# A change to a kernel

A Trainium2 kernel in raw Bass. Each change is traced through the code before it is run; then its result is given, and at the end why.

## The inputs

From the reference program:

~~~python
D_MODEL = 1024
BATCH = 1
SEQ = 256
DEPTH = 1
DEC_BATCH = 1
DEC_SEQ = 1024
PAST_LEN = 512
GRID_W = 64
HEAD_DIM = 128
N_HEADS = D_MODEL // HEAD_DIM
N_KV_HEADS = N_HEADS // 4
Q_BLOCK = 128
ROPE_THETA = 10000.0
ATTN_W = N_HEADS * HEAD_DIM
KV_W = N_KV_HEADS * HEAD_DIM
POOL_WINDOWS = (2, 4, 8, 16)
POOL_GROUPS = len(POOL_WINDOWS)
POOL_W = D_MODEL // 2
POOL_GC = POOL_W // POOL_GROUPS
IN_W = ATTN_W + 2 * KV_W + POOL_W + 2 * D_MODEL
N_EXP_GROUPS = 4
EXP_PER_GROUP = 4
N_EXPERTS = N_EXP_GROUPS * EXP_PER_GROUP
TOP_K = 2
D_EXPERT = 256
EPS = 1e-6
kernel_name = "hybrid_diffusion_prefix_gqa_pool_hiermoe_step"
_drawn_inputs = setup_inputs
def setup_inputs(seed: int = 0) -> dict:
    key = jax.random.key(seed)
    ks = jax.random.split(key, 26)
    f32 = jnp.float32
    nrm = lambda k, shape, s: jax.random.normal(k, shape, f32) * s
    return {
        'x_prompt': nrm(ks[0], (BATCH, SEQ, D_MODEL), 1.0),
        'x_sample': nrm(ks[1], (DEC_BATCH, DEC_SEQ, D_MODEL), 1.0),
        'cache_k': nrm(ks[2], (DEC_BATCH, DEPTH, PAST_LEN, N_KV_HEADS, HEAD_DIM), 1.0),
        'cache_v': nrm(ks[3], (DEC_BATCH, DEPTH, PAST_LEN, N_KV_HEADS, HEAD_DIM), 1.0),
        'c': nrm(ks[4], (DEC_BATCH, D_MODEL), 1.0),
        'c_ctx': nrm(ks[5], (D_MODEL,), 1.0),
        'norm1_g': 1.0 + nrm(ks[6], (DEPTH, D_MODEL), 0.02),
        'norm2_g': 1.0 + nrm(ks[7], (DEPTH, D_MODEL), 0.02),
        'w_ada': nrm(ks[8], (DEPTH, D_MODEL, 6 * D_MODEL), 0.5 * D_MODEL ** -0.5),
        'b_ada': nrm(ks[9], (DEPTH, 6 * D_MODEL), 0.02),
        'w_in': nrm(ks[10], (DEPTH, D_MODEL, IN_W), D_MODEL ** -0.5),
        'q_norm_g': 1.0 + nrm(ks[11], (DEPTH, HEAD_DIM), 0.02),
        'k_norm_g': 1.0 + nrm(ks[12], (DEPTH, HEAD_DIM), 0.02),
        'w_pool': nrm(ks[13], (DEPTH, POOL_GROUPS, POOL_GC, POOL_GC), POOL_GC ** -0.5),
        'pool_scale': 1.0 + nrm(ks[14], (DEPTH, POOL_W), 0.02),
        'w_branch_a': nrm(ks[15], (DEPTH, ATTN_W, D_MODEL), ATTN_W ** -0.5),
        'w_branch_b': nrm(ks[16], (DEPTH, POOL_W, D_MODEL), POOL_W ** -0.5),
        'w_out': nrm(ks[17], (DEPTH, D_MODEL, D_MODEL), D_MODEL ** -0.5),
        'w_router_group': nrm(ks[18], (DEPTH, D_MODEL, N_EXP_GROUPS), D_MODEL ** -0.5),
        'w_router_expert': nrm(ks[19], (DEPTH, D_MODEL, N_EXPERTS), D_MODEL ** -0.5),
        'w_exp_gate': nrm(ks[20], (DEPTH, N_EXPERTS, D_MODEL, D_EXPERT), D_MODEL ** -0.5),
        'w_exp_up': nrm(ks[21], (DEPTH, N_EXPERTS, D_MODEL, D_EXPERT), D_MODEL ** -0.5),
        'w_exp_down': nrm(ks[22], (DEPTH, N_EXPERTS, D_EXPERT, D_MODEL), D_EXPERT ** -0.5),
        'final_norm_g': 1.0 + nrm(ks[23], (D_MODEL,), 0.02),
    }
def setup_inputs(seed=0):
    import zlib
    import numpy as np
    out = dict(_drawn_inputs(seed))
    spreads = {}
    factors = {'cache_k': 8.0,
     'cache_v': 8.0,
     'norm1_g': 2.887,
     'norm2_g': 5.567,
     'q_norm_g': 8.0,
     'k_norm_g': 3.092,
     'pool_scale': 8.0,
     'final_norm_g': 2.902}
    for name, (base, spread) in spreads.items():
        noise = np.random.default_rng([zlib.crc32(name.encode()), seed]).standard_normal(out[name].shape)
        drawn = base * np.exp(spread * noise) if base else spread * noise
        out[name] = __import__('jax').numpy.asarray(drawn.astype(out[name].dtype))
    for name, factor in factors.items():
        out[name] = (out[name] * factor).astype(out[name].dtype)
    return out
~~~

## The kernel

This version passes the check below. Parts that the changes do not touch are left out, as marked.

~~~python
from collections import namedtuple
from contextlib import ExitStack
import numpy as np
import concourse.bass as bass
from concourse import mybir
ALU = mybir.AluOpType
ACT = mybir.ActivationFunctionType
AX = mybir.AxisListType
F32 = mybir.dt.float32
F32R = mybir.dt.float32r
I32 = mybir.dt.int32
P = 128
D = 1024
CTX, LAT, PAST = 256, 1024, 512
TOK = CTX + LAT
TILES = TOK // P
CTX_TILES = CTX // P
# ... lines 18 to 23 left out
EG, EPG, NE, FE = 4, 4, 16, 256
# ... lines 25 to 36 left out
HOME, T = 2, 80
FILLS = -(-TOK // T)
HOMES = HOME * NE
WHOLE = float(3 << 22)
SPARE = max(min(k * -(-(TOK - HOME * T) // T), (2 * TOK - (HOME * T - T + 1) * k) // T) for k in range(1, NE + 1))
SLOTS = HOMES + SPARE
# ... lines 43 to 46 left out
    def step(self, ins):
        ins.then_inc(self.sem, 1)
        self.n += 1
        self.eng.wait_ge(self.sem, self.extra + self.n)
# ... lines 51 to 55 left out
def build(nc, io, last_block=99):
    with ExitStack() as ctx:
        base = (nc.sbuf_base + 31) // 32 * 32
        def at(name, shape, dt, off):
            return nc.alloc_sbuf_tensor_at(name, shape, dt, offset=base + off)
# ... lines 61 to 65 left out
        KB = 1024
        RA, RHL, RKV, RW, RS, RC = 0, 40 * KB, 120 * KB, 176 * KB, 200 * KB, 205 * KB
        psum = ctx.enter_context(nc.psum_tensor("psum", [P, 4096], F32))
# ... lines 69 to 172 left out
        with nc.Block() as block:
            @block.sync
            def _(sp):
# ... lines 176 to 191 left out
                def load_w(n):
                    sp.wait_ge(s["w_lo1"], n)
                    sp.dma_start(w_raw[:], io["w_in"][bass.ds(n, 1)].rearrange("o p k n -> p (o k) n")).then_inc(s["w_in0"], 16)
                def load_ada(n, j):
# ... lines 196 to 199 left out
                    sp.dma_start(adaT[j][:], io["w_adaT"][bass.ds(2 * n + j - 8, 1)].rearrange("o p m k -> p (o m) k")).then_inc(s[f"ada_in{j}"], 16)
# ... lines 201 to 216 left out
                def store_gate(i, j):
                    sp.wait_ge(s[f"gate_r{j}"], i + 1)
                    sp.dma_start(io["gates"][bass.ds(2 * i + j, 1)].rearrange("o p n -> p (o n)"), gst[j][:]).then_inc(s[f"gate_st{j}"], 16)
# ... lines 220 to 598 left out
            def _(pool):
                def split(n, j):
                    pool.wait_ge(s[f"w_hi{j}"], n + 1)
                    nc.gpsimd.tensor_tensor(w_lo[j][:], w_raw[:, :, j * P:(j + 1) * P], w_hi[j][:], ALU.subtract).then_inc(s[f"w_lo{j}"], 1)
# ... lines 603 to 617 left out
                def k_low(j):
                    pool.wait_ge(s["k_hi"], j + 1)
                    nc.gpsimd.tensor_tensor(kT_lo[:, j, 0:TOK], kraw[j][:], kT_hi[:, j, 0:TOK], ALU.subtract).then_inc(s["k_lo"], 1)
# ... lines 621 to 628 left out
                def short_split(z):
# ... lines 630 to 637 left out
                    nc.gpsimd.tensor_tensor(sq_lo[:], q, sq_hi[:], ALU.subtract).then_inc(s["s_q"], 1)
                for z in range(SHORTS + 1):
                    short_split(z)
                    if z == 0:
                        pool.wait_ge(s["cache_hi"], 1)
                        nc.gpsimd.tensor_tensor(kT_lo[:, :, TOK:KEYS], kc_raw[:], kT_hi[:, :, TOK:KEYS], ALU.subtract).then_inc(s["cache_lo"], 1)
            @block.vector
            def _(dve):
# ... lines 646 to 691 left out
                def low(k):
                    dve.wait_ge(s["h_hi_r"], k + 1)
                    nc.vector.tensor_tensor(h_lo[:, k, :], h_full[:, k, :], h_hi[:, k, :], ALU.subtract).then_inc(s["h_lo_r"], 1)
                def first_split(j):
                    dve.wait_ge(s[f"w_hi{j}"], 1)
                    nc.vector.tensor_tensor(w_lo[j][:], w_raw[:, :, j * P:(j + 1) * P], w_hi[j][:], ALU.subtract).then_inc(s[f"w_lo{j}"], 1)
# ... lines 698 to 833 left out
                def short_norm(z):
                    dve.wait_ge(s["s_exped"], GRP * (z + 1))
                    own.step(nc.vector.reciprocal(short_inv[:], short_sum[:]))
                    nc.vector.tensor_tensor(sprob[:], sprob[:], short_inv[:].unsqueeze(2).broadcast_to([P, GRP, CTX]), ALU.mult).then_inc(s["s_normed"], 1)
# ... lines 838 to 887 left out
        gt2_row = [at(f"gt2_row{q}", [P, KC, P], F32, RA + (16 + 4 * q) * KB) for q in range(2)]
# ... lines 889 to 938 left out
        def over_units(eng, prologue, step, epilogue, own=None, per=0, merge_weights=lambda: None):
# ... lines 940 to 963 left out
        def routed(name, shape, dt=F32):
# ... lines 965 to 969 left out
        def early_routed(name, shape, dt=F32):
# ... lines 971 to 978 left out
        either = early_routed("either", [P, TILES, NE], F32R)
# ... lines 980 to 983 left out
        hotT = early_routed("hotT", [P, 2, TILES, HOMES], F32R)
        assert e_at[0] <= RHL
        hot_e = [at(f"hot_e{c}", [P, EARLY, T], F32R, RHL + (40 + 8 * c) * KB) for c in range(2)]
        full = at("full", [P, TILES, NE], F32, RHL + 51 * KB)
# ... lines 988 to 997 left out
        above = routed("above", [P, 2, TILES, HOMES])
        hotB = routed("hotB", [P, 2 * TILES, T], F32R)
        hotW = routed("hotW", [P, 2 * TILES, 2, HOMES], F32R)
        above_s = at("above_s", [P, 2 * TILES, SPARE], F32, RA)
        hotT_s = at("hotT_s", [P, 2 * TILES, SPARE], F32R, RA + 3 * KB)
        hotW_s = at("hotW_s", [P, 2 * TILES, 2, SPARE], F32R, RA + 6 * KB)
        w_hi_top = routed("w_hi_top", [P, 2 * TILES], F32R)
        w_lo_top = routed("w_lo_top", [P, 2 * TILES])
        id_sum = routed("id_sum", [P, HOMES])
        trash = routed("trash", [P, HOMES])
        assert r_at[0] <= RC
        k_at = [RHL + 56 * KB]
        def kept(name, shape, dt):
            k_at[0] += (4 * int(np.prod(shape[1:])) + 31) // 32 * 32
            return at(name, shape, dt, k_at[0] - (4 * int(np.prod(shape[1:])) + 31) // 32 * 32)
        ids = kept("ids", [P, SLOTS], I32)
        wrow = kept("wrow", [P, SPARE], I32)
        n_spare = kept("n_spare", [P, 1], I32)
        out_ids = kept("out_ids", [P, SLOTS], I32)
        w_slot = kept("w_slot", [P, SLOTS], F32)
        w_top = kept("w_top", [P, 2, TILES], F32)
        chosen = kept("chosen", [P, 2, TILES, NE], F32)
# ... lines 1020 to 1027 stand in the diff
        for n, w in ROUTE_TABLES:
            tabs[n] = route[:, o:o + w]
            o += w
        for n in "g_max e_sum e_dif e_w mask ranks onehot ids_ps weights_ps rows dve_c".split():
            s["r_" + n] = sem("b4_" + n)
        gu_raw = [at(f"gu_raw{q}", [P, 2, KC, 2 * P], F32, RA + 16 * q * KB) for q in range(2)]
        gu_lo = [at(f"gu_lo{q}", [P, 2, KC, 2 * P], F32R, RA + 16 * q * KB) for q in range(2)]
        gu_hi = [at(f"gu_hi{q}", [P, 2, KC, 2 * P], F32R, RKV + 16 * q * KB) for q in range(2)]
        dn_hi = [at(f"dn_hi{q}", [P, 2, D], F32R, RKV + (32 + 8 * q) * KB) for q in range(2)]
        dn_raw = [at(f"dn_raw{q}", [P, 2, D], F32, RKV + (48 + 8 * q) * KB) for q in range(2)]
        dn_lo = [at(f"dn_lo{q}", [P, 2, D], F32R, RKV + (48 + 8 * q) * KB) for q in range(2)]
# ... lines 1039 to 1047 stand in the diff
        hid_lo = [at(f"hid_lo{q}", [P, 2, 2 * T], F32R, (RW + 22 * KB, RS)[q]) for q in range(2)]
        x_s = at("x_s", [P, KC, T], F32, RW + 8 * KB)
        sig_s, hid_s = (at(n, [P, 2, P], F32, RHL + o * KB) for n, o in (("sig_s", 48), ("hid_s", 49)))
        hidT_s = at("hidT_s", [P, 2, T], F32, RHL + 50 * KB)
        x_row = [kept(f"x_row{j}", [P, 1], I32) for j in range(2)]
        y_row = [kept(f"y_row{j}", [P, 1], I32) for j in range(2)]
# ... lines 1054 to 1059 stand in the diff
            return psum[:, o:o + 1024].rearrange("p (b n) -> p b n", n=512)[:, :, 0:4 * T].rearrange("p b (k t) -> p b k t", t=T)
        x_turned = turned_at(XT_PS)
# ... lines 1062 to 1070 left out
        def over_experts(eng, step, own=None, per=0):
# ... lines 1072 to 1082 left out
        def later(e, n):
            return not isinstance(e, int) or e >= n
        def more(e, n):
            return not isinstance(e, int) or e + n < NE
# ... lines 1087 to 1095 left out
        BY_PE = (0, 1, 2, 3, 4, 6, 8)
        BY_DVE = [t for t in range(TILES) if t not in BY_PE]
        def total(t):
            return psum[:, 1024 * (t % 4):1024 * (t % 4) + D]
# ... lines 1100 to 1103 left out
        with nc.Block() as block:
            @block.sync
            def _(sp):
# ... lines 1107 to 1204 left out
                def load_gu(e, q, c):
                    sp.wait_ge(s["e_gu"], 2 * e + c - 3)
                    sp.dma_start(gu_raw[q][:, c], w_gu[bass.ds(e, 1), :, c].rearrange("o p k n -> p (o k) n")).then_inc(s[f"e_gu_in{q}{c}"], 16)
                def load_dn(e, q):
                    sp.wait_ge(s["e_down"], 2 * e - 2)
                    sp.dma_start(dn_raw[q][:], w_dn[bass.ds(e, 1)].rearrange("o p k n -> p (o k) n")).then_inc(s[f"e_dn_in{q}"], 16)
                def step(e, q):
                    if more(e, 2):
                        load_gu(e + 2, q, 0)
                        load_gu(e + 2, q, 1)
                    if later(e, 1) and more(e, 1):
                        load_dn(e + 1, 1 - q)
# ... lines 1217 to 1221 left out
                for q in range(2):
                    sp.dma_start(gt2_row[q][:], row_of("gt2", q)).then_inc(s["f_rows"], 16)
# ... lines 1224 to 1232 left out
            def _(pool):
                def split(x, w=None):
# ... lines 1235 to 1247 left out
                    nc.gpsimd.tensor_tensor(q_lo[x.par][:], q, q_hi[x.par][:], ALU.subtract).then_inc(s["a_q_lo_r"], 1)
                def step(w, x, n, second=False):
                    if n is not None:
                        split(n, w)
# ... lines 1252 to 1256 left out
                for j in range(2):
                    pool.wait_ge(s["r_rows"], j + 1)
                    pass_wait(pool)
                    nc.gpsimd.indirect_dma_start(xg[j][0:T, :], None, io["h2d"], bass.IndirectOffsetOnAxis(x_row[j][0:T, :], 0)).then_inc(s[f"e_xg{j}"], 16)
                own = Tally(pool, s["e_pool_c"])
                def load_x(e, r):
                    pool.wait_ge(s["e_turned"], 2 * e + r - 1)
                    pass_wait(pool)
                    own.step(nc.gpsimd.tensor_copy(x_row[r][0:T, :], (out_ids if later(e, 2) else ids)[0:T, bass.ds(2 * e + r, 1)]))
                    pass_wait(pool)
                    nc.gpsimd.indirect_dma_start(xg[r][0:T, :], None, io["h2d"], bass.IndirectOffsetOnAxis(x_row[r][0:T, :], 0),
                                                 bounds_check=TOK - 1, oob_is_err=False).then_inc(s[f"e_xg{r}"], 16)
                def add_y(e, r):
                    pool.wait_ge(s["e_y"], 2 * e + r + 1)
                    own.step(nc.gpsimd.tensor_copy(y_row[r][0:T, :], out_ids[0:T, bass.ds(2 * e + r, 1)]))
                    pass_wait(pool)
                    nc.gpsimd.indirect_dma_start(io["y_sum"], bass.IndirectOffsetOnAxis(y_row[r][0:T, :], 0), yst[r][0:T, :], None,
                                                 compute_op=ALU.add).then_inc(s[f"e_y_st{r}"], 16)
                def step(e, q):
                    if more(e, 2):
                        load_x(e + 2, 0)
                        load_x(e + 2, 1)
                    if later(e, 1):
                        add_y(e - 1, 0)
                        add_y(e - 1, 1)
                pool.wait_ge(s["a_fill"], 16 * (TILES + 3))
                pool.wait_ge(s["r_rows"], 4)
# ... lines 1284 to 1292 stand in the diff
                    nc.gpsimd.dma_start(route[:], io["route"]).then_inc(s["o_in"], 16)
                    pool.wait_ge(s["r_rows"], 6)
                    with pool.Fori(0, SPARE) as i:
                        own.enter(i, 3)
                        pass_wait(pool)
                        own.step(nc.gpsimd.tensor_copy(x_row[0][0:T, :], ids[0:T, bass.ds(i + HOMES, 1)]))
                        own.step(nc.gpsimd.tensor_copy(x_row[1][:], wrow[:, bass.ds(i, 1)]))
                        for dst, rows, index in ((xg[0][0:T, :], io["h2d"], x_row[0][0:T, :]),
# ... lines 1301 to 1303 left out
                            nc.gpsimd.indirect_dma_start(dst, None, rows, bass.IndirectOffsetOnAxis(index, 0)).then_inc(s["o_in"], 16)
                        own.step(nc.gpsimd.tensor_copy(y_row[0][0:T, :], out_ids[0:T, bass.ds(i + HOMES, 1)]))
                        pool.wait_ge(s["o_y"], i + 1)
                        pass_wait(pool)
                        nc.gpsimd.indirect_dma_start(io["y_sum"], bass.IndirectOffsetOnAxis(y_row[0][0:T, :], 0), yst[0][0:T, :], None,
# ... lines 1309 to 1315 left out
            def _(pe):
                def head(x, g):
# ... lines 1318 to 1324 left out
                    elif g == 1:
                        pe.wait_ge(s["c_gate1"], 1)
                    elif g:
# ... lines 1328 to 1338 left out
                def values(x, c):
                    b, g = c % 3, c // 3
                    m, last = uses(x, g), c == x.keys // P - 1
# ... lines 1342 to 1378 left out
                def step(w, x, n, second=False):
                    for g in range(GRP):
                        block_(w, g)
                        if g < GRP - 1:
                            head(x, g + 1)
                    if n is not None:
                        head(n, 0)
                    tail(w)
# ... lines 1387 to 1523 left out
                def slot_weights(c):
                    pe.wait_ge(s["r_onehot"], 4)
                    for t in range(TILES):
                        hot = hot_e[c][:, t, :] if t < EARLY else hot_l[:, c, t - EARLY, :]
                        mm = pe.matmul(psum[0:T, WEIGHTS:WEIGHTS + 2 * HOMES], hot, hotW[:, c * TILES + t, :, :].rearrange("p n s -> p (n s)"),
# ... lines 1529 to 1531 left out
                def turn(e, r):
                    pe.wait_ge(s[f"e_xg{r}"], 16 * e + 16)
                    if at_start(e, 1):
                        if e:
                            pe.wait_ge(s["e_x_lo"], r + 1)
                        elif r:
# ... lines 1538 to 1540 left out
                    dst = turned_at(Y_PS if at_start(e, r) else XT_PS)
# ... lines 1542 to 1544 left out
                def gate_up(e, q, c):
# ... lines 1546 to 1548 left out
                    if later(e, 1):
                        pe.wait_ge(s["e_gu_s"], 2 * e + c - 1)
                    elif c == 0:
# ... lines 1552 to 1563 left out
                def down(e, q, r):
                    pe.wait_ge(s["e_dn_hi"], e + 1)
# ... lines 1566 to 1575 stand in the diff
                            for c in range(2):
                                mm = pe.matmul(psum[0:T, o + 512 * h:o + 512 * (h + 1)], x[q][:, c, r * T:(r + 1) * T], w[q][:, c, 512 * h:512 * (h + 1)],
                                               start=(n == 0 and c == 0), stop=(n == 2 and c == 1))
                    mm.then_inc(s["e_down"], 1)
                def step(e, q):
                    if later(e, 2) and more(e, 1):
                        turn(e + 1, 0)
                    gate_up(e, q, 0)
                    if not later(e, 2):
                        turn(e + 1, 0)
                    if later(e, 1):
                        down(e - 1, 1 - q, 0)
                    if more(e, 1):
                        turn(e + 1, 1)
                    gate_up(e, q, 1)
                    if later(e, 1):
                        down(e - 1, 1 - q, 1)
# ... lines 1593 to 1596 left out
                over_experts(pe, step)
                down(NE - 1, 1, 0)
# ... lines 1599 to 1605 stand in the diff
                        mm = pe.matmul(psum[0:T, WEIGHTS:WEIGHTS + 2 * SPARE], hotB[:, c, :], hotW_s[:, c, :, :].rearrange("p n s -> p (n s)"),
                                       start=(c == 0), stop=(c == 2 * TILES - 1))
                    mm.then_inc(s["r_ids_ps"], 1)
                    with pe.Fori(0, SPARE) as i:
# ... lines 1610 to 1623 left out
                        for h in range(2):
                            for c in range(2):
                                mm = pe.matmul(psum[0:T, Y_PS + 512 * h:Y_PS + 512 * (h + 1)], hidT_s[:, c, :], dn_raw[0][:, c, 512 * h:512 * (h + 1)],
# ... lines 1627 to 1629 left out
                def residual(t):
                    if t >= 4:
                        pe.wait_ge(s["f_normed"], t - 3)
                    if t in BY_DVE:
# ... lines 1634 to 1667 stand in the diff
            def _(act):
                def head(x, g):
# ... lines 1670 to 1687 left out
                def step(w, x, n, second=False):
                    for g in range(GRP):
                        high(w, 3 * g + 1)
                        high(w, 3 * g + 2)
                        if g < GRP - 1:
                            high(w, 3 * g + 3)
                            head(x, g + 1)
                        if second:
                            v_high(1, g)
                    row(w)
                    if n is not None:
                        head(n, 0)
                    high(x, 0)
# ... lines 1701 to 1782 left out
                def x_high(e, q, r):
                    act.wait_ge(s["e_turned"], 2 * e + r + 1)
                    if later(e, 2):
                        act.wait_ge(s["e_gu"], 2 * e - 2)
                    nc.scalar.copy(xT[q][:, :, r * T:(r + 1) * T].rearrange("p (b k) t -> p b k t", b=2),
                                   turned_at(Y_PS if at_start(e, r) else XT_PS)).then_inc(s["e_x_hi"], 1)
# ... lines 1789 to 1794 left out
                def from_low(e, c):
                    act.wait_ge(s["e_gu"], 2 * e + c + 1)
                    if later(e, 1):
                        act.wait_ge(s["e_gu_s"], 2 * e + c - 1)
                    nc.scalar.copy(gu_x[c][:], products(c)[:, :, 2 * T:4 * T]).then_inc(s["e_gu_x"], 1)
                def sigmoid(e, c):
                    act.wait_ge(s["e_gu_s"], 2 * e + c + 1)
                    if later(e, 1):
                        act.wait_ge(s["e_hid"], 2 * e + c - 1)
                    nc.scalar.activation(sig[c][:], gu_s[c][:, 0, :], ACT.Sigmoid).then_inc(s["e_sig"], 1)
                def hidden_high(e, q, c):
                    act.wait_ge(s["e_hid"], 2 * e + c + 1)
                    if later(e, 2):
                        act.wait_ge(s["e_down"], 2 * e - 2)
                    nc.scalar.copy(hid_hi[q][:, c, :], hid[c][:]).then_inc(s["e_hid_hi"], 1)
                def y_out(e, r):
# ... lines 1811 to 1817 stand in the diff
                    if more(e, 1):
                        gu_high(e + 1, 1 - q, 0)
                    from_low(e, 0)
                    if not later(e, 1):
                        x_high(1, 1, 0)
                        x_high(1, 1, 1)
                    sigmoid(e, 0)
                    hidden_high(e, q, 0)
                    if later(e, 1):
                        y_out(e - 1, 0)
                        if more(e, 1):
                            x_high(e + 1, 1 - q, 1)
                    if more(e, 1):
                        gu_high(e + 1, 1 - q, 1)
                    dn_high(e, q)
                    from_low(e, 1)
                    sigmoid(e, 1)
                    hidden_high(e, q, 1)
                    if later(e, 1):
                        y_out(e - 1, 1)
# ... lines 1838 to 1843 stand in the diff
                        act.wait_ge(s["o_turned"], i + 1)
                        nc.scalar.copy(x_s[:].rearrange("p (b k) t -> p b k t", b=2), x_turned).then_inc(s["o_xT"], 1)
# ... lines 1846 to 1850 left out
                        nc.scalar.mul(yst[0][0:T, :], psum[0:T, Y_PS:Y_PS + D], w_slot[0:T, bass.ds(i + HOMES, 1)]).then_inc(s["o_y"], 1)
# ... lines 1852 to 1855 left out
                for t in range(TILES):
                    act.wait_ge(s["f_sum"], t + 1)
                    nc.scalar.activation(junk[t % 2][:], total(t), ACT.Square, accum_out=ssq[:, t:t + 1]).then_inc(s["f_sq"], 1)
# ... lines 1859 to 1862 left out
            def _(dve):
# ... lines 1864 to 1875 left out
                def low(x, c):
                    b, g = c % 3, c // 3
                    dve.wait_ge(s[f"a_t_hi{b}"], uses(x, g) + 1)
                    nc.vector.tensor_tensor(pT_lo[b][g % 2][:], psum[:, TP + 512 * b:TP + 512 * b + 512], pT_hi[b][g % 2][:],
                                            ALU.subtract).then_inc(s[f"a_t_lo{b}"], 1)
# ... lines 1881 to 1890 left out
                def v_low(kv, g):
                    v = split_rows(kv, g)
                    dve.wait_ge(s["a_v_hi"], GRP * kv + g + 1)
                    nc.vector.tensor_tensor(v_lo[v], vals[v], v_hi[v], ALU.subtract).then_inc(s["a_v_lo"], 1)
                def step(w, x, n, second=False):
                    for g in range(GRP):
                        low(w, 3 * g + 1)
                        if g < GRP - 1:
                            head(x, g + 1)
                        elif n is not None:
                            head(n, 0)
                        low(w, 3 * g + 2)
                        if g < GRP - 1:
                            low(w, 3 * g + 3)
                        if second:
                            v_low(1, g)
                    inverse_sums(x)
                    out(w)
                    low(x, 0)
# ... lines 1910 to 1918 left out
                def pool_low(k):
                    dve.wait_ge(s["m_pl_hi"], k + 1)
                    nc.vector.tensor_tensor(pool_lo[:, k, :], pool_raw[k][:], pool_hi[:, k, :], ALU.subtract).then_inc(s["m_pl_lo"], 1)
# ... lines 1922 to 1929 left out
                def merge_weights():
                    for q in range(2):
                        dve.wait_ge(s["m_b_hi"], q + 1)
                        nc.vector.tensor_tensor(wb_lo[q][:], wb_raw[q][:], wb_hi[q][:], ALU.subtract).then_inc(s["m_b_lo"], 1)
# ... lines 1934 to 1942 left out
                def h_low(c):
                    dve.wait_ge(s["m_at_hi"], c + 1)
                    tt(h_lo[:, c, :], qT[:, c, :], h_hi[:, c, :], ALU.subtract).then_inc(s["m_at_lo"], 1)
                def b_low(n):
                    dve.wait_ge(s["m_b_hi"], n + 1)
                    tt(wb_lo[n % 4][:], wb_raw[n % 4][:], wb_hi[n % 4][:], ALU.subtract).then_inc(s["m_b_lo"], 1)
                def a_low(n):
                    dve.wait_ge(s["m_a_hi"], n + 1)
                    tt(wa_lo[n % 2][:], wa_raw[n % 2][:], wa_hi[n % 2][:], ALU.subtract).then_inc(s["m_a_lo"], 1)
# ... lines 1952 to 1964 left out
                def wo_low(k):
                    dve.wait_ge(s["m_wo_hi"], k + 1)
                    tt(wo_lo[k][:], wo_raw[k][:], wo_hi[k][:], ALU.subtract).then_inc(s["m_wo_lo"], 1)
# ... lines 1968 to 1981 left out
                def low(t, n, ks=slice(0, KC)):
                    dve.wait_ge(s["m_mh"], n)
                    tt(ml[t % 2][:, ks, :], merged[:, ks, t * P:(t + 1) * P], mh[t % 2][:, ks, :], ALU.subtract).then_inc(s["m_ml"], 1)
# ... lines 1985 to 2111 left out
                own.step(nc.vector.tensor_copy(id_sum[0:T, :], psum[0:T, IDS:IDS + HOMES]))
                dve.sem_inc(s["r_rows"], 1)
                def split_weights():
                    own.step(nc.vector.tensor_copy(w_hi_top[:], w_top[:].rearrange("p c t -> p (c t)")))
                    own.step(tt(w_lo_top[:], w_top[:].rearrange("p c t -> p (c t)"), w_hi_top[:], ALU.subtract))
                split_weights()
                for c in range(2):
                    own.step(tt(halves(above[:])[:, c, :, 1, :], chosen[:, c], full[:], ALU.mult))
                    own.step(tt(halves(above[:])[:, c, :, 0, :], chosen[:, c], halves(above[:])[:, c, :, 1, :], ALU.subtract))
                ab = [P, 2 * TILES, HOMES]
                above_ = above[:].rearrange("p c t n -> p (c t) n")
                own.step(tt(hotW[:, :, 0, :], above_, w_hi_top[:].unsqueeze(2).broadcast_to(ab), ALU.mult))
                tt(hotW[:, :, 1, :], above_, w_lo_top[:].unsqueeze(2).broadcast_to(ab), ALU.mult).then_inc(s["r_onehot"], 1)
                own.step(ts(ids[0:T, 0:HOMES], id_sum[0:T, :], -1.0, 0.0, ALU.add, ALU.max))
# ... lines 2126 to 2130 left out
                own.step(nc.vector.scalar_tensor_tensor(trash[0:T, :], id_sum[0:T, :], 0.0, tabs["trash"][0:T, 0:HOMES], ALU.is_equal, ALU.mult))
                own.step(nc.vector.scalar_tensor_tensor(out_ids[0:T, 0:HOMES], id_sum[0:T, :], -1.0, trash[0:T, :], ALU.add, ALU.add))
                def slot_table():
                    own.step(tt(fills[:], count[:].unsqueeze(2).broadcast_to([P, NE, FILLS]),
                                tabs["tile0"].unsqueeze(1).broadcast_to([P, NE, FILLS]), ALU.is_gt))
                    own.step(nc.vector.reduce_sum(n_tiles[:], fills[:], AX.X))
                    own.step(tt(sums[:], tabs["upto"].rearrange("p (e f) -> p e f", f=NE), n_tiles[:].unsqueeze(1).broadcast_to([P, NE, NE]), ALU.mult))
# ... lines 2138 to 2140 left out
                    own.step(nc.vector.tensor_copy(w_slot[0:T, 0:HOMES], psum[0:T, WEIGHTS:WEIGHTS + HOMES]))
                    own.step(tt(w_slot[0:T, 0:HOMES], w_slot[0:T, 0:HOMES], psum[0:T, WEIGHTS + HOMES:WEIGHTS + 2 * HOMES], ALU.add))
                    dve.sem_inc(s["r_rows"], 1)
# ... lines 2144 to 2164 stand in the diff
                    hi, lo = (xT[q][:, :, (r + d) * T:(r + d + 1) * T].rearrange("p (b k) t -> p b k t", b=2) for d in (0, 2))
                    tt(lo, turned_at(Y_PS if at_start(e, r) else XT_PS), hi, ALU.subtract).then_inc(s["e_x_lo"], 1)
                def gu_low(e, q, c):
                    dve.wait_ge(s["e_gu_hi"], 2 * e + c + 1)
                    tt(gu_lo[q][:, c], gu_raw[q][:, c], gu_hi[q][:, c], ALU.subtract).then_inc(s["e_gu_lo"], 1)
                def dn_low(e, q):
                    dve.wait_ge(s["e_dn_hi"], e + 1)
                    tt(dn_lo[q][:], dn_raw[q][:], dn_hi[q][:], ALU.subtract).then_inc(s["e_dn_lo"], 1)
                def hidden(e, c):
                    dve.wait_ge(s["e_gu_x"], 2 * e + c + 1)
                    if later(e, 1):
# ... lines 2176 to 2181 left out
                    if later(e, 1):
                        dve.wait_ge(s["e_hid_lo"], 2 * e + c - 1)
                    tt(hid[c][:], gu_s[c][:, 1, :], sig[c][:], ALU.mult).then_inc(s["e_hid"], 1)
                def hidden_low(e, q, c):
                    dve.wait_ge(s["e_hid_hi"], 2 * e + c + 1)
                    tt(hid_lo[q][:, c, :], hid[c][:], hid_hi[q][:, c, :], ALU.subtract).then_inc(s["e_hid_lo"], 1)
                def step(e, q):
                    if later(e, 1) and more(e, 1):
                        x_low(e + 1, 1 - q, 0)
                    if more(e, 1):
                        gu_low(e + 1, 1 - q, 0)
                    if not later(e, 1):
                        x_low(1, 1, 0)
                        x_low(1, 1, 1)
                    hidden(e, 0)
                    hidden_low(e, q, 0)
                    if later(e, 1) and more(e, 1):
                        x_low(e + 1, 1 - q, 1)
                    if more(e, 1):
                        gu_low(e + 1, 1 - q, 1)
                    else:
                        dn_low(e, q)
                    hidden(e, 1)
                    hidden_low(e, q, 1)
                    if more(e, 1):
                        dn_low(e, q)
# ... lines 2208 to 2210 left out
                slot_table()
                gu_low(0, 0, 1)
# ... lines 2213 to 2220 stand in the diff
                    own.step(tt(starts[:], ends[:], n_tiles[:], ALU.subtract))
                    own.step(ts(starts[:], starts[:], float(HOMES - HOME), None, ALU.add))
# ... lines 2223 to 2225 left out
                    for c in range(2):
                        own.step(tt(by_pick[:, c], chosen[:, c], starts[:].unsqueeze(1).broadcast_to(te), ALU.mult))
# ... lines 2228 to 2237 left out
                    own.step(tt(above_s[:], begin.unsqueeze(2).broadcast_to(sb), tabs["slot"][:, HOMES:SLOTS].unsqueeze(1).broadcast_to(sb), ALU.is_equal))
                    w_flat = w_top[:].rearrange("p c t -> p (c t)")
                    own.step(nc.vector.tensor_copy(w_hi_top[:], w_flat))
                    own.step(tt(w_lo_top[:], w_flat, w_hi_top[:], ALU.subtract))
                    for c in range(2):
                        h = slice(c * TILES, (c + 1) * TILES)
                        own.step(tt(hotT_s[:, h, :], above_s[:, h, :], tabs["token"].unsqueeze(2).broadcast_to([P, TILES, SPARE]), ALU.mult))
                        own.step(tt(hotB[:, h, :], posB[:, h].unsqueeze(2).broadcast_to(bb), col, ALU.is_equal))
                    own.step(tt(hotW_s[:, :, 0, :], above_s[:], w_hi_top[:].unsqueeze(2).broadcast_to(sb), ALU.mult))
                    own.step(tt(hotW_s[:, :, 1, :], above_s[:], w_lo_top[:].unsqueeze(2).broadcast_to(sb), ALU.mult))
                    dve.sem_inc(s["r_onehot"], 1)
                    own.step(tt(past[:], tabs["slot"][:, 0:SPARE].unsqueeze(2).broadcast_to([P, SPARE, NE]),
                                ends[:].unsqueeze(1).broadcast_to([P, SPARE, NE]), ALU.is_ge))
# ... lines 2251 to 2256 left out
                    own.step(ts(ids[0:T, HOMES:SLOTS], id_sum[0:T, 0:SPARE], -1.0, 0.0, ALU.add, ALU.max))
                    own.step(nc.vector.scalar_tensor_tensor(trash[0:T, 0:SPARE], id_sum[0:T, 0:SPARE], 0.0, tabs["trash"][0:T, HOMES:SLOTS], ALU.is_equal, ALU.mult))
                    own.step(nc.vector.scalar_tensor_tensor(out_ids[0:T, HOMES:SLOTS], id_sum[0:T, 0:SPARE], -1.0, trash[0:T, 0:SPARE], ALU.add, ALU.add))
                    own.step(nc.vector.tensor_copy(w_slot[0:T, HOMES:SLOTS], psum[0:T, WEIGHTS:WEIGHTS + SPARE]))
                    own.step(tt(w_slot[0:T, HOMES:SLOTS], w_slot[0:T, HOMES:SLOTS], psum[0:T, WEIGHTS + SPARE:WEIGHTS + 2 * SPARE], ALU.add))
# ... lines 2262 to 2270 left out
                tt, ts = nc.vector.tensor_tensor, nc.vector.tensor_scalar
                def gate(t):
# ... lines 2273 to 2279 stand in the diff
                    dve.wait_ge(s["f_sq"], t + 2)
                    own.step(ts(a, ssq[:, t:t + 2], 1.0 / D, EPS, ALU.mult, ALU.add))
# ... lines 2282 to 2286 left out
                    for u in (t, t + 1):
                        nc.vector.scalar_tensor_tensor(x1[:, u, :], total(u), rstd[:, u:u + 1], final_g[:], ALU.mult, ALU.mult).then_inc(s["f_normed"], 1)
                dve.wait_ge(s["f_rows"], 32)
                for t in range(0, TILES, 2):
                    gate(t)
                    gate(t + 1)
                    for u in (t, t + 1):
                        if u in BY_DVE:
# ... lines 2295 to 2305 left out
def route_tables():
    p, rep = np.arange(P), lambda v: np.broadcast_to(np.asarray(v).reshape(1, -1), (P, np.size(v)))
    tabs = {
# ... lines 2309 to 2315 left out
        "col": rep(p), "row": p[:, None], "trash": TOK + 1 + p[:, None] + P * np.where(np.arange(SLOTS) == HOMES - 1, 2, np.arange(SLOTS) % 2)[None, :],
# ... lines 2317 to 2335 left out
def layouts(a):
# ... lines 2337 to 2339 left out
    cols = lambda v: v.reshape(-1, P).T
# ... lines 2341 to 2372 left out
    for name, shape in (("y", (TOK, D)), ("out_k", (KV, HD, CTX)), ("out_v", (KV, HD, CTX))):
        io[name] = nc.dram_tensor(name, shape, f32, kind="ExternalOutput").ap()
    for name, shape in (("gates", (2 * KC, P, TOK)), ("poolT", (4, P, TOK)), ("rows", (14 * KC, P)), ("csd", (2, D)), ("h2d", (TOK, D)), ("y_sum", (TOK + 3 * P, D))):
# ... lines 2376 to 2380 left out
~~~

## The check

Each version is built for the chip and then run in the instruction-level simulator with its race detector on. The run must end, and the outputs must be finite and agree with the reference within bounds. A version can fail by a data race, a semaphore race, a deadlock, NaN or inf, wrong values, a read of memory that it has not written, or a refusal by the build. The simulator fills memory that was never written with NaN and refuses most reads of bytes that still belong to an earlier tile. The race detector takes semaphore waits and drains, with what follows from them, as order. Queue order serves between TensorE's matmuls and transposes, except in the row-tile case below; on another engine it does not order a compute instruction's write after an earlier compute instruction's read, whatever the distance. It also counts as data races, when nothing orders them, two engines on one PSUM bank and 32-partition quadrant, reads included; two matmuls from different row tiles of one tiling mode into one bank and quadrant; and two Pool instructions in which different Q7 cores both read or both write the same 16 partitions, the cores being counted from each operand's start partition. A wait on an engine's compute instruction covers its earlier compute instructions. Most reads of SBUF or PSUM bytes last written under another tensor's name are refused, padding included.

## Change 1, to the kernel above

~~~diff
--- before.py
+++ after.py
@@ -1020,8 +1020,8 @@
         ranks = kept("ranks", [P, TILES, NE], F32)
         n_tiles, ends = (kept(n, [P, NE], F32) for n in ("n_tiles", "ends"))
         cols = kept("cols", [P, P], F32)
-        tile_at, last_row = kept("tile_at", [P, TILES], F32), kept("last_row", [P, 2], F32)
-        last_at = kept("last_at", [P, 2, TILES], F32)
+        tile_at, last_row = kept("tile_at", [P, TILES], F32), kept("last_row", [P, 1], F32)
+        last_at = kept("last_at", [P, TILES], F32)
         assert k_at[0] <= RHL + 60 * KB
         o = 0
         tabs = {}
@@ -1039,9 +1039,8 @@
         xg = [at(f"xg{j}", [P, D], F32, RA + (32 + 4 * j) * KB) for j in range(2)]
         xT = [at(f"xT{q}", [P, KC, 4 * T], F32R, (RW + 8 * KB, RHL + 60 * KB)[q]) for q in range(2)]
         yst = [at(f"yst{j}", [P, D], F32, RHL + (40 + 4 * j) * KB) for j in range(2)]
-        hot_last = [at(f"hot_last{r}", [P, TILES, P], F32, RHL + (60 + 5 * r) * KB) for r in range(2)]
-        y_last = [[at(f"y_last{r}{q}", [P, D], F32, o) for q, o in enumerate(os)]
-                  for r, os in enumerate(((RW + 12 * KB, RW + 16 * KB), (RA + 28 * KB, RHL + 70 * KB)))]
+        hot_last = at("hot_last", [P, TILES, P], F32, RHL + 60 * KB)
+        y_last = [at(f"y_last{q}", [P, D], F32, RW + (12 + 4 * q) * KB) for q in range(2)]
         gu_x, gu_s = ([at(f"{n}{c}", [P, 2, 2 * T], F32, RHL + o * KB + 1728 * c) for c in range(2)] for n, o in (("gu_x", 74), ("gu_s", 48)))
         sig, hid = ([at(f"{n}{c}", [P, 2 * T], F32, RHL + o * KB + 896 * c) for c in range(2)] for n, o in (("sig", 52), ("hid", 54)))
         hid_hi = [at(f"hid_hi{q}", [P, 2, 2 * T], F32R, (RS + 2 * KB, RHL + 78 * KB)[q]) for q in range(2)]
@@ -1054,6 +1053,7 @@
         w_gu = io["w_gu"].rearrange("(e p) (c k n) -> e p c k n", p=P, k=KC, n=2 * P)
         w_dn = io["w_dn"].rearrange("(e p) (k n) -> e p k n", p=P, n=D)
         XT_PS, GU_PS, HT_PS, Y_PS = 2048, ((0, 512), (1024, 1536)), 1024, 3072
+        LAST_PS, LAST = (XT_PS, 0), 2
         def at_start(e, r):
             return isinstance(e, int) and e < 2 and r
         def turned_at(o):
@@ -1284,9 +1284,10 @@
                 load_x(1, 0)
                 load_x(1, 1)
                 over_experts(pool, step, own, 4)
+                add_y(NE - 1, 0)
                 n_left = pool.value_load(n_spare[0:1, 0:1], min_val=0, max_val=SPARE)
-                for r in range(2):
-                    pool.wait_ge(s[f"e_y_st{r}"], 16 * (NE - 1))
+                pool.wait_ge(s["e_y_st0"], 16 * NE)
+                pool.wait_ge(s["e_y_st1"], 16 * (NE - 1))
                 own = Tally(pool, s["o_pool_c"])
                 def body():
                     pool.wait_ge(s["e_down"], 2 * NE)
@@ -1566,10 +1567,10 @@
                     pe.wait_ge(s["e_dn_lo"], e + 1)
                     pe.wait_ge(s["e_hid_hi"], 2 * e + 2)
                     pe.wait_ge(s["e_hid_lo"], 2 * e + 2)
-                    o = Y_PS if more(e, 1) else (Y_PS, 0)[r]
-                    if later(e, 1) and o:
+                    o = Y_PS if more(e, 1) else LAST_PS[r]
+                    if later(e, 1) and more(e, 1):
                         pe.wait_ge(s["e_y"], 2 * e + r)
-                    elif r and o:
+                    elif r and more(e, 1):
                         pe.wait_ge(s["e_y"], 1)
                     for n, (x, w) in enumerate(((hid_hi, dn_hi), (hid_hi, dn_lo), (hid_lo, dn_hi))):
                         for h in range(2):
@@ -1599,7 +1600,8 @@
                 down(NE - 1, 1, 1)
                 def body():
                     pe.wait_ge(s["r_onehot"], 5)
-                    pe.wait_ge(s["e_y"], 2 * NE + 2)
+                    pe.wait_ge(s["e_y"], 2 * NE - 1)
+                    pe.wait_ge(s["f_gated"], LAST)
                     for c in range(2 * TILES):
                         mm = pe.matmul(psum[0:T, IDS_S:IDS_S + SPARE], hotB[:, c, :], hotT_s[:, c, :], start=(c == 0), stop=(c == 2 * TILES - 1))
                     for c in range(2 * TILES):
@@ -1634,34 +1636,30 @@
                         pe.wait_ge(s["f_summed"], BY_DVE.index(t) + 1)
                     for h in (0, 512):
                         pe.matmul(total(t)[:, h:h + 512], ident[:], x1[:, t, h:h + 512], start=True, stop=False)
-                def last(t, r):
-                    end = t in BY_DVE and r == 1
+                def last(t):
+                    end = t in BY_DVE
                     for h in (0, 512):
-                        mm = pe.matmul(total(t)[:, h:h + 512], hot_last[r][0:T, t, :], y_last[r][int(t >= CTX_TILES)][0:T, h:h + 512], start=False, stop=end)
+                        mm = pe.matmul(total(t)[:, h:h + 512], hot_last[0:T, t, :], y_last[int(t >= CTX_TILES)][0:T, h:h + 512], start=False, stop=end)
                     if end:
                         mm.then_inc(s["f_sum"], 1)
                 def join(t):
-                    pe.wait_ge(s["f_gated"], t + 1)
+                    pe.wait_ge(s["f_gated"], LAST + t + 1)
                     for h in (0, 512):
                         mm = pe.matmul(total(t)[:, h:h + 512], ident[:], y[t][:, h:h + 512], start=False, stop=True)
                     mm.then_inc(s["f_sum"], 1)
                 pe.wait_ge(s["f_clear"], 1)
                 residual(1)
+                pe.wait_ge(s["e_y"], 2 * NE - 1)
+                residual(3)
                 residual(2)
-                pe.wait_ge(s["e_y"], 2 * NE)
-                last(1, 0)
-                last(2, 0)
-                pe.wait_ge(s["e_y"], 2 * NE + 2)
-                for t in (0, 3):
-                    residual(t)
-                    last(t, 0)
+                pe.wait_ge(s["f_gated"], LAST)
+                residual(0)
                 for t in range(4):
-                    last(t, 1)
+                    last(t)
                 for t in range(TILES):
                     if t >= 4:
                         residual(t)
-                        last(t, 0)
-                        last(t, 1)
+                        last(t)
                     if t in BY_PE:
                         join(t)
             @block.scalar
@@ -1811,7 +1809,8 @@
                     act.wait_ge(s["e_down"], 2 * e + r + 1)
                     if later(e, 1):
                         act.wait_ge(s[f"e_y_st{r}"], 16 * e)
-                    nc.scalar.mul(yst[r][0:T, :], psum[0:T, Y_PS:Y_PS + D], w_slot[0:T, bass.ds(2 * e + r, 1)]).then_inc(s["e_y"], 1)
+                    o = Y_PS if more(e, 1) else LAST_PS[r]
+                    nc.scalar.mul(yst[r][0:T, :], psum[0:T, o:o + D], w_slot[0:T, bass.ds(2 * e + r, 1)]).then_inc(s["e_y"], 1)
                 def step(e, q):
                     if later(e, 1) and more(e, 1):
                         x_high(e + 1, 1 - q, 0)
@@ -1838,6 +1837,7 @@
                 x_high(0, 0, 0)
                 x_high(0, 0, 1)
                 over_experts(act, step)
+                y_out(NE - 1, 0)
                 def body():
                     with act.Fori(0, SPARE) as i:
                         gate = psum[0:T, 0:2 * FE].rearrange("p (c h n) -> p c h n", c=2, h=2)[:, :, 0, :]
@@ -2144,21 +2144,19 @@
                 def last_rows():
                     own.step(nc.vector.tensor_copy(cols[:], tabs["col"]))
                     own.step(ts(tile_at[:], tabs["token"], tabs["row"], -1.0, ALU.subtract, ALU.add))
-                    own.step(nc.vector.tensor_copy(last_row[0:T, :], out_ids[0:T, HOMES - 2:HOMES]))
-                    own.step(tt(last_at[0:T], last_row[0:T].unsqueeze(2).broadcast_to([T, 2, TILES]),
-                                tile_at[0:T].unsqueeze(1).broadcast_to([T, 2, TILES]), ALU.subtract))
+                    own.step(nc.vector.tensor_copy(last_row[0:T, :], out_ids[0:T, HOMES - 1:HOMES]))
+                    own.step(tt(last_at[0:T], last_row[0:T].broadcast_to([T, TILES]), tile_at[0:T], ALU.subtract))
                 def to_tokens():
                     shape = [T, TILES, P]
                     dve.wait_ge(s["e_gu"], 2 * NE)
-                    for r in range(2):
-                        own.step(tt(hot_last[r][0:T], cols[0:T].unsqueeze(1).broadcast_to(shape), last_at[0:T, r].unsqueeze(2).broadcast_to(shape), ALU.is_equal))
-                def last_out(r):
-                    n, o = 2 * (NE - 1) + r, (Y_PS, 0)[r]
+                    own.step(tt(hot_last[0:T], cols[0:T].unsqueeze(1).broadcast_to(shape), last_at[0:T].unsqueeze(2).broadcast_to(shape), ALU.is_equal))
+                def last_out():
+                    n = 2 * NE - 1
                     dve.wait_ge(s["f_rows"], 32)
                     dve.wait_ge(s["e_down"], n + 1)
                     for q in range(2):
-                        nc.vector.scalar_tensor_tensor(y_last[r][q][0:T, :], psum[0:T, o:o + D], w_slot[0:T, n:n + 1],
-                                                       gt2_row[q][0:T].rearrange("p k n -> p (k n)"), ALU.mult, ALU.mult).then_inc(s["e_y"], 1)
+                        nc.vector.scalar_tensor_tensor(y_last[q][0:T, :], psum[0:T, 0:D], w_slot[0:T, n:n + 1],
+                                                       gt2_row[q][0:T].rearrange("p k n -> p (k n)"), ALU.mult, ALU.mult).then_inc(s["f_gated"], 1)
                 tt = nc.vector.tensor_tensor
                 def x_low(e, q, r):
                     dve.wait_ge(s["e_x_hi"], 2 * e + r + 1)
@@ -2213,8 +2211,7 @@
                 last_rows()
                 over_experts(dve, step)
                 to_tokens()
-                last_out(0)
-                last_out(1)
+                last_out()
                 def body():
                     dve.wait_ge(s["e_down"], 2 * NE)
                     dve.wait_ge(s["o_in"], 16)
@@ -2273,7 +2270,7 @@
                     dve.wait_ge(landed[t], Y_IN[t])
                     tt(y[t][:], y[t][:], gt2_row[int(t >= CTX_TILES)][:].rearrange("p k n -> p (k n)"), ALU.mult).then_inc(s["f_gated"], 1)
                 def join(t):
-                    dve.wait_ge(s["f_gated"], t + 1)
+                    dve.wait_ge(s["f_gated"], LAST + t + 1)
                     tt(x1[:, t, :], x1[:, t, :], y[t][:], ALU.add).then_inc(s["f_summed"], 1)
                 def finish(t):
                     r, a, b = rstd[:, t:t + 2], nsq[:, t:t + 2], ntmp[:, t:t + 2]
~~~

### Trace

1. Hunks in order.
 - Tables: `last_row` becomes [P,1] and `last_at` becomes [P,TILES].
 - `hot_last` is one 5 KiB buffer at RHL+60K. `y_last` is two buffers at RW+12K and RW+16K.
 - New constants: `LAST_PS=(2048,0)` and `LAST=2`.
 - Pool: `add_y(NE-1,0)` is added, and the `e_y_st0` wait becomes 16*NE.
 - PE: `down` uses `LAST_PS` for expert 15 and drops its `e_y` wait there. `body` waits `e_y` 31 and `f_gated` 2. `last`, `join` and the order of `residual` change.
 - ACT: `y_out` picks its bank, and `y_out(NE-1,0)` is added.
 - DVE: `last_rows`, `to_tokens` and `last_out` shrink to one slot. `last_out` increments `f_gated`. `join` waits `LAST+t+1`.

2. Tables. `last_row` is padded to 32 bytes. `last_at` is 40 bytes, padded to 64, where it was 80 padded to 96. The `kept` region shrinks, so its assert holds. `last_row[0:T].broadcast_to([T,TILES])` expands a [T,1] operand against `tile_at[0:T]` of [80,10]. `last_at[0:T].unsqueeze(2)` expands to [80,10,128], which matches `hot_last[0:T]`. Every byte read of `last_row`, `tile_at`, `cols` and `last_at` has an earlier `own.step` writer under the same name.

3. PE `down(15,1,0)`. Before, it wrote 3072..4095 after `e_y`>=30. Now it writes 2048..3071 (banks 4 and 5) with no `e_y` wait. Can ACT or DVE still be reading the turned x there? The last readers are `x_high(15,1)` and `x_low(15,·)`, both in step 14. `down` waits `e_hid_hi`>=32 and `e_hid_lo`>=32, which come from `hidden_high` and `hidden_low` of step 15, later on the same two engines. A wait on an engine's compute instruction covers its earlier compute instructions, so those reads are ordered. The earlier writers of these banks are PE `turn` calls.

4. PE `down(15,1,1)` writes banks 0 and 1, which `gate_up` c=0 filled. Their ACT and DVE readers precede the same two waits. For other experts `more(e,1)` holds: e=0, r=1 waits 1; e=7 waits 14 and 15; e=14 waits 28 and 29. Inside the Fori, e is not an int, so `more` is true and the bank stays Y_PS.

5. ACT `y_out(15,0)`. It waits `e_down`>=31, met by `down(15,1,0)`, and `e_y_st0`>=240, which is the 15 adds of experts 0..14. `o=2048` matches what `down` wrote. Its increment takes `e_y` from 30 to 31. The operands are PSUM in, SBUF out and a [T,1] scale, which ScalarE allows. Meanwhile PE can write banks 0 and 1 and DVE can read them; ACT reads 4 and 5. No bank is shared.

6. Pool `add_y(15,0)`. It waits `e_y`>=31, and only ACT increments `e_y` now.
 - Is `y_row[0]` still read by the previous DMA? `y_out(15,0)` waited `e_y_st0`>=240 first, so that DMA has ended.
 - The copy uses `own` after `over_experts`. Its last steps, for e=15, already call `own.step` in static code, because `more(e,2)` has to be false there. The lines of `over_experts` itself are left out.
 - Slot 30's trash is `TOK+1+p+128*0-1`, rows 1280..1359, inside the 1664 rows of `y_sum`.

7. Do two accumulating DMAs clash? The Trainium skill's DMA page says that an accumulate reads its destination and writes it later, so another accumulate's write in between can be lost. Whether a token may sit in slot (14,1) and in (15,0) is decided in lines left out. `y_out(15,0)` waits only on `e_y_st0`, so no printed line orders `add_y(15,0)` after `add_y(14,1)` has landed. The pair (e-1,1) and (e,0) has the same printed relation for every earlier e, and that code passes the check. Whether `pass_wait`, whose body is left out and which the new call goes through too, gives any order is not printed. The gap between the two is shorter at the tail, since `down(15,·,0)` follows `down(14,·,1)` closely. On the printed lines this stays an open question for the chip. For the check, the new pair is of a kind it has accepted fourteen times.

8. Spare body. Pool now waits `e_y_st0`>=256 and `e_y_st1`>=240, the exact totals of 16 and 15 adds. Does the body's `yst[0]` write by ACT overtake the DMA read of `add_y(15,0)`? That write follows PE's turn and products of the gathered rows. Pool issues those gathers only after the 256 wait, so the read is finished. PE `body` overwrites PSUM after `e_y`>=31 (ACT done with banks 4 and 5) and `f_gated`>=2 (DVE done with 0 and 1). DVE calls `last_out()` before `body`, so no cycle forms.

9. Deadlock. Pool's new wait needs ACT `y_out(15,0)`, which needs PE `down(15,1,0)` and the DMA of `add_y(14,0)`, issued earlier on Pool. None of those needs a later Pool instruction. `last_out` needs `e_down`>=32 and `f_rows`>=32, from PE and SP as before.

10. Final PE order. After `f_clear` comes `residual(1)`, banks 2 and 3, as before. Then `e_y`>=31 frees banks 6 and 7 (`y_out(14,1)`) for `residual(3)` and banks 4 and 5 (`y_out(15,0)`) for `residual(2)`. `f_gated`>=2 then frees banks 0 and 1 for `residual(0)`. All four are opened with start=True before `last(0..3)` adds with start=False, each in its own two banks. `last` reads `hot_last` and `y_last`; both DVE writers are covered by `f_gated`>=2. For t=4, `residual(4)` waits `f_normed`>=1; for t=9 it waits 6.

11. `f_gated` numbering. `last_out` gives 1 and 2, and `gate(t)` gives t+3. PE `join` waits 3 for t=0, 7 for t=4 and 11 for t=8. DVE `join` waits 8, 10 and 12 for t=5, 7 and 9. BY_DVE tiles get stop from `last(t)`, which also increments `f_sum`; the others get it from `join`. Each tile increments once, in order.

12. `y_last` addresses. RW+12K..20K overlaps `xT[0]` (RW+8K..18K), whose last reader is `gate_up(14)`. PE's `e_down`>=32 covers that. `hot_last` overlaps `xT[1]`, and `to_tokens` waits `e_gu`>=32. Its bytes and waits are sound.

13. Values. Slot 30 now goes into `y_sum` ungated, and `gate(t)` multiplies the sum by the gt2 row. Slot 31 is gated in `last_out` and spread by the one-hot. Each contributes once.

14. Readers of `y_sum`. The loads of `y[t]` and what they wait on are left out. A conditional spare loop also writes `y_sum`, so a load must follow its end on Pool, behind the 256 wait. Whether the unseen lines use that or the old per-slot count is not printed; neither is any unseen wait on `f_gated`.

15. Weighing. No printed line yields a fault. The riskiest new access is the extra accumulate into `y_sum` from `yst[0]`, closed before the spare loop by `pool.wait_ge(s["e_y_st0"], 16 * NE)`. The residue is a race in unseen lines. A pass is expected.

Verdict before the run: it passes the check (chance of passing: 80 in 100).

### Result

The version passed the check.

## Why change 1 passed

A near version failed with a semaphore race:

~~~text
SemaphoreRace: DVE (I-11121) increments semaphore 225:b5_y from 31 to 32 and is not ordered after Pool (I-4012)'s wait for it >= 31, which can be met by Activation (I-9195) (incremented it to 31) and also by this update: on hardware the wait may pass after either.
~~~

From that version to this one (the hunks that bear on the fault; 2 others are left out):

~~~diff
--- before.py
+++ after.py
@@ -1600,5 +1601,6 @@
                 def body():
                     pe.wait_ge(s["r_onehot"], 5)
-                    pe.wait_ge(s["e_y"], 2 * NE + 1)
+                    pe.wait_ge(s["e_y"], 2 * NE - 1)
+                    pe.wait_ge(s["f_gated"], LAST)
                     for c in range(2 * TILES):
                         mm = pe.matmul(psum[0:T, IDS_S:IDS_S + SPARE], hotB[:, c, :], hotT_s[:, c, :], start=(c == 0), stop=(c == 2 * TILES - 1))
@@ -1642,5 +1644,5 @@
                         mm.then_inc(s["f_sum"], 1)
                 def join(t):
-                    pe.wait_ge(s["f_gated"], t + 1)
+                    pe.wait_ge(s["f_gated"], LAST + t + 1)
                     for h in (0, 512):
                         mm = pe.matmul(total(t)[:, h:h + 512], ident[:], y[t][:, h:h + 512], start=False, stop=True)
@@ -1648,8 +1650,9 @@
                 pe.wait_ge(s["f_clear"], 1)
                 residual(1)
+                pe.wait_ge(s["e_y"], 2 * NE - 1)
+                residual(3)
                 residual(2)
-                pe.wait_ge(s["e_y"], 2 * NE + 1)
+                pe.wait_ge(s["f_gated"], LAST)
                 residual(0)
-                residual(3)
                 for t in range(4):
                     last(t)
@@ -1807,5 +1810,6 @@
                     if later(e, 1):
                         act.wait_ge(s[f"e_y_st{r}"], 16 * e)
-                    nc.scalar.mul(yst[r][0:T, :], psum[0:T, Y_PS:Y_PS + D], w_slot[0:T, bass.ds(2 * e + r, 1)]).then_inc(s["e_y"], 1)
+                    o = Y_PS if more(e, 1) else LAST_PS[r]
+                    nc.scalar.mul(yst[r][0:T, :], psum[0:T, o:o + D], w_slot[0:T, bass.ds(2 * e + r, 1)]).then_inc(s["e_y"], 1)
                 def step(e, q):
                     if later(e, 1) and more(e, 1):
@@ -2153,5 +2157,5 @@
                     for q in range(2):
                         nc.vector.scalar_tensor_tensor(y_last[q][0:T, :], psum[0:T, 0:D], w_slot[0:T, n:n + 1],
-                                                       gt2_row[q][0:T].rearrange("p k n -> p (k n)"), ALU.mult, ALU.mult).then_inc(s["e_y"], 1)
+                                                       gt2_row[q][0:T].rearrange("p k n -> p (k n)"), ALU.mult, ALU.mult).then_inc(s["f_gated"], 1)
                 tt = nc.vector.tensor_tensor
                 def x_low(e, q, r):
@@ -2267,5 +2271,5 @@
                     tt(y[t][:], y[t][:], gt2_row[int(t >= CTX_TILES)][:].rearrange("p k n -> p (k n)"), ALU.mult).then_inc(s["f_gated"], 1)
                 def join(t):
-                    dve.wait_ge(s["f_gated"], t + 1)
+                    dve.wait_ge(s["f_gated"], LAST + t + 1)
                     tt(x1[:, t, :], x1[:, t, :], y[t][:], ALU.add).then_inc(s["f_summed"], 1)
                 def finish(t):
~~~

The easiest place to break is the count that releases `add_y(NE - 1, 0)`. It waits `e_y` >= 31, and only ACT's `y_out(NE - 1, 0)` fills `yst[0]`. The printed lines now leave ACT as the only incrementer of `e_y`, so 31 can only mean that this write is done. DVE's two `last_out` updates go to `f_gated`, which DVE alone raises. The readers follow with `LAST`, `LAST + t + 1` and `e_y` >= `2 * NE - 1`.

The near version ended `last_out` with `.then_inc(s["e_y"], 1)`. Its DVE wait, `e_down` >= 32, follows `down(NE - 1, 1, 1)`, which writes PSUM at 0 with no `e_y` wait. Nothing orders DVE behind ACT's step to 31, so a DVE update could be what satisfies Pool. That is the message: Pool's wait for >= 31 met "by Activation" and "also by this update". Pool could then add an unfinished `yst[0]`.

The kernel before the change also had DVE raise `e_y`. There Pool's highest wait was 30, and `down(NE - 1, 1, 0)` waited `e_y` >= 30 before DVE could start, so ACT's 30 came first.

The deciding rule lies behind the message: an update that could also meet a wait must be ordered after it, or after the increments that the wait counts.

The trace in hindsight. The forecast was right. Step 6 decided it with "only ACT increments `e_y` now", and step 11 recounted `f_gated` correctly. The trace never asks what DVE's increments would do on `e_y`. Step 15 names the accumulate from `yst[0]` as riskiest and credits the 256 wait, which leaves out the `e_y` count that releases it.

Step 7 leans on left-out `pass_wait` and on code already accepted. Step 6 infers part of `over_experts`, and step 14 rests on unseen loads.

The pass settles the check's view of steps 6, 8, 9 and 10. It does not settle step 7's lost-accumulate question on the chip, which is not run.

To carry over. When a change adds a consumer waiting on a semaphore's count near its end, list every engine that increments it. If another engine's update could also meet the wait and is not ordered after the intended increment, as DVE's on `e_y` was not, the wait does not prove that the data is ready.
